# Two-block sequence model with attention, state-space layers and feed-forward layers

A Trainium2 kernel in Tile, and a series of changes to it. Each change is traced through the code, then its result is given.

The kernel runs a 1024 by 1024 activation through attention, state-space and feed-forward layers, keeping each layer's result in DRAM. Most matmul operands are split into a high and a low part, and most projections sum three products on the tensor engine in `K.A` tiles of two PSUM banks or `K.B` tiles of one. In `ssd_layer` each of four groups has ten units (two `states`, four `inputs`, four `gates`), and while one group is projected the eight token chunks of the previous group go through `within`, `heads`, `between`, `norm` and `flip` (the first chunk's `within` comes already after unit 8 of its own group), with chunk n working in `rf[n % 3]`. Tile supplies the semaphores and slots from the traced reads and writes. `turn` and `issue_after(anchor(K))` additionally queue the traced tensor-engine work behind the last tensor-engine instruction.

## The inputs

The reference program's inputs, by name, type and shape:

~~~text
x: float32 [1, 1024, 1024]
positions: int32 [1, 1024]
ab_w_in: float32 [1, 1024, 1952]
ab_conv_w: float32 [1, 4, 512]
ab_conv_b: float32 [1, 512]
ab_gate_a_w: float32 [1, 8, 64, 64]
ab_gate_a_b: float32 [1, 512]
ab_gate_x_w: float32 [1, 8, 64, 64]
ab_gate_x_b: float32 [1, 512]
ab_lambda: float32 [1, 512]
mla_q_norm: float32 [1, 256]
mla_kv_norm: float32 [1, 128]
mla_w_uq: float32 [1, 256, 768]
mla_w_ukv: float32 [1, 128, 1024]
ab_w_out: float32 [1, 1024, 1024]
ab_ln_g: float32 [1, 1024]
ab_ln_b: float32 [1, 1024]
ssd_w_in: float32 [1, 1024, 5152]
ssd_conv_w: float32 [1, 4, 3072]
ssd_conv_b: float32 [1, 3072]
ssd_dt_bias: float32 [1, 32]
ssd_a_log: float32 [1, 32]
ssd_d: float32 [1, 32]
ssd_norm: float32 [1, 2048]
ssd_w_out: float32 [1, 2048, 1024]
ssd_ln_g: float32 [1, 1024]
ssd_ln_b: float32 [1, 1024]
ffn1_pre_g_2: float32 [1, 1024]
ffn1_w_in_2: float32 [1, 1024, 5632]
ffn1_w_out_2: float32 [1, 2816, 1024]
ffn1_post_g_2: float32 [1, 1024]
mix_pre_g_2: float32 [1, 1024]
w_mix_in_2: float32 [1, 1024, 2048]
a_re_2: float32 [1, 32, 64]
a_im_2: float32 [1, 32, 64]
log_dt_2: float32 [1, 32]
b_re_2: float32 [1, 32, 64, 16]
b_im_2: float32 [1, 32, 64, 16]
c_re_2: float32 [1, 32, 16, 64]
c_im_2: float32 [1, 32, 16, 64]
d_skip_2: float32 [1, 512]
w_glu_2: float32 [1, 512, 512]
b_glu_2: float32 [1, 512]
w_mix_out_2: float32 [1, 1024, 1024]
mix_post_g_2: float32 [1, 1024]
ffn2_pre_g_2: float32 [1, 1024]
ffn2_w_in_2: float32 [1, 1024, 5632]
ffn2_w_out_2: float32 [1, 2816, 1024]
ffn2_post_g_2: float32 [1, 1024]
~~~

## The kernel

This version passes the check below. Parts that the changes do not touch are left out, as marked.

~~~python
import math
from contextlib import ExitStack, contextmanager, nullcontext
import numpy as np
import concourse.bass as bass
import concourse.tile as tile
from concourse import mybir
from concourse._compat import with_exitstack
from concourse.masks import make_identity
F32 = mybir.dt.float32
F32R = mybir.dt.float32r
I32 = mybir.dt.int32
AF = mybir.ActivationFunctionType
ALU = mybir.AluOpType
AX = mybir.AxisListType
P = 128
T = 1024
D = 1024
NT = T // P
NK = D // P
NEG = -1.0e30
SQRT2 = math.sqrt(2.0)
_PK = {}
_pk_n = 0
def _col(name, n):
    global _pk_n
    _PK[name] = (_pk_n, n)
    _pk_n += n
# ... lines 28 to 36 left out
def _pools(ctx, tc):
    K = Ctx()
    K.tc = tc
    K.nc = tc.nc
    E = mybir.EngineType
    K.pe, K.sp, K.act, K.dve, K.pool = E.PE, E.SP, E.Activation, E.DVE, E.Pool
    mk = lambda n, b, **kw: ctx.enter_context(tc.tile_pool(name=n, bufs=b, **kw))
# ... lines 44 to 60 left out
    def nm(p):
        K.n += 1
        return f"{p}{K.n}"
    K.nm = nm
    K.X = lambda dt=F32R: K.px.tile([P, 4, 1024], dt, tag="x", name=nm("x"))
    K.P2 = lambda dt=F32: K.pp.tile([P, 2, 1024], dt, tag="p", name=nm("p"))
    K.Q2 = lambda dt=F32: K.pq.tile([P, 2, 1024], dt, tag="q", name=nm("q"))
    K.R2 = lambda dt=F32: K.pr.tile([P, 2, 1024], dt, tag="r", name=nm("r"))
    K.S = lambda dt=F32: K.ps.tile([P, 1024], dt, tag="s", name=nm("s"))
    K.L = lambda dt=F32: K.pl.tile([P, 1024], dt, tag="l", name=nm("l"))
    K.A = lambda: K.pA.tile([P, 1024], F32, tag="a", name=nm("pa"))
    K.B = lambda: K.pB.tile([P, 512], F32, tag="b", name=nm("pb"))
    K.junk = lambda: K.pj.tile([P, 512], mybir.dt.bfloat16, tag="j", name=nm("j"))
    K.DR = lambda shape, dt=F32: K.pd.tile(shape, dt, tag=nm("dt"), name=nm("d"))
    def small(cols, tag, dt=F32, bufs=2):
        return K.pt.tile([P, cols], dt, tag=tag, name=nm(tag), bufs=bufs)
    K.small = small
    return K
def anchor(K, engine=None):
    for i in reversed(K.nc.cur_bb.bb.instructions):
        if i.engine == (engine or K.pe):
            return i
    return None
@contextmanager
def deferred(K, after):
    traced = K.nc.cur_bb.bb.instructions
    last = traced[-1]
    yield
    if after is None:
        return
    for i in reversed(K.nc.cur_bb.bb.instructions):
        if i is last:
            break
        if i.engine == K.sp or type(i).__name__ == "InstMemset":
            K.tc.add_manual_dep(i, after.name, mybir.DependencyInfo(
                mybir.DependencyClass.NoSync, mybir.DependencyReason.DATA), reason="deferred")
def marks(K):
    return [anchor(K, e) for e in (K.act, K.dve, K.pool)]
@contextmanager
def behind(K, ins):
    with ExitStack() as st:
        for i in ins:
            st.enter_context(K.tc.issue_after(i))
        yield
def split(K, hi, lo, src, eng=None):
    K.nc.scalar.activation(hi, src, AF.Copy)
    (eng or K.nc.vector).tensor_tensor(lo, src, hi.bitcast(F32), ALU.subtract)
def scale_rows(K, st, gain, k0, n):
    for k in range(n):
        K.nc.scalar.activation(st[:, k, :], st[:, k, :], AF.Copy, scale=col(K, gain, k0 + k))
def wload(K, src, a, b, gain=None, k0=0):
    n = a * b
    st = K.pwst.tile([P, 1024], F32, tag="wst", name=K.nm("wst"))
    hi = K.pwh.tile([P, 1024], F32R, tag="whi", name=K.nm("whi"))
    lo = K.pwl.tile([P, 1024], F32R, tag="wlo", name=K.nm("wlo"))
    K.nc.sync.dma_start(st[:, :n].rearrange("p (a b) -> p a b", a=a), src)
    if gain is not None:
        scale_rows(K, st[:, :n].rearrange("p (a b) -> p a b", a=a), gain, k0, a)
    split(K, hi[:, :n], lo[:, :n], st[:, :n])
    v = lambda t: t[:, :n].rearrange("p (a b) -> p a b", a=a)
    return v(hi), v(lo)
def kp(ap):
    return ap.rearrange("(k p) c -> p k c", p=P)
def turn(K, trace):
    with K.tc.issue_after(anchor(K)):
        trace()
def proj_list(K, ps, terms, mid=None):
    n = len(terms)
    with ExitStack() as st:
        for k, (wh, wl, xh, xl) in enumerate(terms):
            if mid is not None and k == n // 2:
                turn(K, mid)
                st.enter_context(K.tc.issue_after(anchor(K)))
            for m, (w, x) in enumerate(((wh, xh), (wh, xl), (wl, xh))):
                for h in (0, 512):
                    K.nc.tensor.matmul(ps[:, h:h + 512], w, x[:, h:h + 512],
                                       start=k == 0 and m == 0, stop=k == n - 1 and m == 2)
def proj_fm(K, ps, w, xt, nk=NK, mid=None):
    proj_list(K, ps, [(w[0][:, k, :], w[1][:, k, :], xt("h", k), xt("l", k)) for k in range(nk)], mid)
def lead(K, ws, xt):
    out = [K.A() for _ in ws]
    with K.tc.issue_after(anchor(K) if K.last is None else K.last):
        for h in (0, 512):
            for a, w in zip(out, ws):
                for k in range(NK):
                    for m, (l, r) in enumerate(((w[0], "h"), (w[0], "l"), (w[1], "h"))):
                        K.nc.tensor.matmul(a[:, h:h + 512], l[:, k, :], xt(r, k)[:, h:h + 512],
                                           start=k == 0 and m == 0, stop=k == NK - 1 and m == 2)
    return out
def transpose_tokens(K, xn, i, XT):
    for g in range(2):
        b = K.B()
        for q in range(4):
            K.nc.tensor.transpose(b[:, q * P:(q + 1) * P], xn[:, (4 * g + q) * P:(4 * g + q + 1) * P], K.ident)
        bv = b.rearrange("p (q t) -> p q t", q=4)
        hi = XT["h"][g][:, :, i * P:(i + 1) * P]
        lo = XT["l"][g][:, :, i * P:(i + 1) * P]
        split(K, hi, lo, bv)
def new_xt(K):
    XT = {"h": [K.X(), K.X()], "l": [K.X(), K.X()]}
    get = lambda s, k: XT[s][k // 4][:, k % 4, :]
    return XT, get
def col(K, name, j=0, n=1, p0=0, p1=P):
    c0, _ = _PK[name]
    return K.pk[p0:p1, c0 + j:c0 + j + n]
def exp_poly(K, out, x, r, k, ki):
    nc = K.nc
    big = 12582912.0
    nc.vector.tensor_scalar(r, x, -87.0, 87.0, ALU.max, ALU.min)
    nc.vector.tensor_scalar(k, r, 1.4426950408889634, big, ALU.mult, ALU.add)
    nc.vector.tensor_scalar(k, k, big, None, ALU.subtract)
    nc.vector.scalar_tensor_tensor(r, k, -0.693359375, r, ALU.mult, ALU.add)
    nc.vector.scalar_tensor_tensor(r, k, 2.12194440e-4, r, ALU.mult, ALU.add)
# ... lines 174 to 178 left out
def softplus(K, out, x, e, s, q, ki):
    nc = K.nc
    nc.vector.tensor_scalar(e, x, -1.0, None, ALU.mult)
    nc.vector.tensor_tensor(e, e, x, ALU.min)
    exp_poly(K, e, e, s, q, ki)
    nc.vector.tensor_scalar(s, e, 2.0, None, ALU.add)
    nc.vector.reciprocal(s, s)
    nc.vector.tensor_tensor(s, s, e, ALU.mult)
    nc.vector.tensor_tensor(q, s, s, ALU.mult)
    nc.vector.tensor_scalar(e, q, 2.0 / 17, None, ALU.mult)
    for n in (15, 13, 11, 9, 7, 5, 3):
        nc.vector.scalar_tensor_tensor(e, e, 2.0 / n, q, ALU.add, ALU.mult)
    nc.vector.scalar_tensor_tensor(e, e, 2.0, s, ALU.add, ALU.mult)
    nc.vector.scalar_tensor_tensor(out, x, 0.0, e, ALU.max, ALU.add)
def rsqrt_col(K, out, v, n, scale, eps, mul=1.0, tag="rs"):
    V = K.nc.vector
    t = K.small(3 * n, f"{tag}{n}", bufs=2 if n == 1 else 1)
    a, y, c = (t[:, j * n:(j + 1) * n] for j in range(3))
    V.tensor_scalar(a, v, scale, eps, ALU.mult, ALU.add)
    V.tensor_scalar(y.bitcast(I32), a.bitcast(I32), -0.5, 1597463007.0, ALU.mult, ALU.add)
    V.tensor_scalar(a, a, -0.5, None, ALU.mult)
    for step in range(3):
        if n == 1:
            V.scalar_tensor_tensor(c, y, a, y, ALU.mult, ALU.mult)
        else:
            V.tensor_tensor(c, y, y, ALU.mult)
            V.tensor_tensor(c, c, a, ALU.mult)
        last = step == 2
        V.scalar_tensor_tensor(out if last and mul == 1.0 else y, c, 1.5, y, ALU.add, ALU.mult)
    if mul != 1.0:
        V.tensor_scalar(out, y, mul, None, ALU.mult)
def sin_tables(K, pos, cos, sin, ang, n):
    nc = K.nc
    nc.sync.dma_start(n.bitcast(I32), pos.to_broadcast([P, T]))
    nc.vector.tensor_copy(ang, n.bitcast(I32))
    nc.vector.tensor_scalar(ang, ang, col(K, "r_freq"), None, ALU.mult)
    for _ in sin_cos(K, sin, cos, ang, n, col(K, "r_sgn")):
        pass
def _parts(*bits):
    out, rest = [], 2 * math.pi
    for b in bits:
        q = 2.0 ** (b - 1 - math.floor(math.log2(rest)))
        out.append(math.floor(rest * q) / q)
        rest -= out[-1]
    return (*out, rest)
_TURN2, _TURN3 = _parts(17), _parts(8, 12)
def reduce_2pi(K, out, ang, n, few=False):
    nc = K.nc
    big = 12582912.0
    nc.vector.tensor_scalar(n, ang, 1.0 / (2 * math.pi), big, ALU.mult, ALU.add)
    yield
    nc.vector.tensor_scalar(n, n, big, None, ALU.subtract)
    yield
    for c in _TURN2 if few else _TURN3:
        nc.vector.scalar_tensor_tensor(out, n, -c, ang, ALU.mult, ALU.add)
        ang = out
        yield
    nc.vector.tensor_scalar(out, out, 3.1415925, -3.1415925, ALU.min, ALU.max)
    yield
def sin_cos(K, sin, cos, ang, n, sgn, few=False):
    yield from reduce_2pi(K, sin, ang, n, few)
    K.nc.scalar.activation(cos, sin, AF.Abs)
    K.nc.scalar.activation(cos, cos, AF.Sin, scale=-1.0, bias=K.half_pi)
    K.nc.scalar.activation(sin, sin, AF.Sin, scale=sgn)
    yield
def conv4(K, out, src, wname, j, nm, bname, copy=False):
    nc = K.nc
    w = lambda k: col(K, wname, k * nm + j)
    raw = src
    if copy:
        raw = K.pwl.tile([P, 1024], F32, tag="wlo", name=K.nm("raw"))
        nc.scalar.activation(raw, src, AF.Copy)
    nc.scalar.activation(out, src, AF.Identity, bias=col(K, bname, j), scale=w(3))
    for s in (1, 2, 3):
        nc.vector.scalar_tensor_tensor(out[:, s:], raw[:, :T - s], w(3 - s), out[:, s:], ALU.mult, ALU.add)
def attention(K, qb_passes, table, scale, vt, out, p0, ring, chunks):
    nc = K.nc
    st = K.small(24, "ast", bufs=3)
    low, tot, rec = (st[:, 8 * n:8 * n + 8] for n in range(3))
    for j in range(4):
# ... lines 259 to 261 left out
        for u in range(2):
            qb = 2 * j + u
            kend = (qb + 1) * P
            if j > 1 or u == 0:
                a = K.A()
            av = a if j > 1 else a[:, 512 * u:512 * u + 512]
            ps = qb_passes(qb)
            for h in range(0, kend, 512):
                e = min(kend, h + 512)
                for m, (lt, rt) in enumerate(ps):
                    nc.tensor.matmul(av[:, h:e], lt, rt[:, h:e], start=m == 0, stop=m == len(ps) - 1)
            s = ring(kend)
            sm.append(s)
            off = 896 - P * qb
            nc.vector.tensor_tensor_reduce(
                s, av[:, :kend], table[:, off:off + kend], -scale, 3.0e38, ALU.add, ALU.min, low[:, qb:qb + 1])
            nc.scalar.activation(s, s, AF.Exp, bias=low[:, qb:qb + 1], scale=-1.0, accum_out=tot[:, qb:qb + 1])
        o = K.B()
        for k0 in range(0, n, 2):
# ... lines 281 to 303 left out
def layer_a(K, I, XT, get):
# ... lines 305 to 358 left out
    rst = {}
    def low(c0, nt, name, scale):
        raws = []
        rq = K.Q2()
# ... lines 363 to 407 left out
    nc.sync.dma_start(kr_d[1][0:32, :], krl[0:32].bitcast(F32))
    def gate(m):
        a = K.A()
        proj_fm(K, a, wload(K, w_in[:, :, 512 + m * P:512 + (m + 1) * P], NK, P), get)
        sg = K.S()
        nc.scalar.activation(sg, a, AF.Silu)
        if m < 4:
            nc.vector.tensor_tensor(sg, sg, hs[m], ALU.mult)
            nc.sync.dma_start(ydram[m], sg)
        else:
            nc.sync.dma_start(gdram[m - 4], sg)
# ... lines 419 to 422 left out
    def qproj(c0):
        a = K.A()
        proj_list(K, a, [(wq[k][0][:, 0, c0:c0 + P], wq[k][1][:, 0, c0:c0 + P], cq[k][:, 0, :], cq[k][:, 1, :]) for k in range(2)])
        return a
# ... lines 427 to 431 left out
    def rotary(r):
        t1, t2 = K.S(), K.S()
        nc.vector.tensor_tensor(t1, qproj(512 + r * P), cs[:, 0, :], ALU.mult)
        nc.vector.tensor_tensor(t2, qproj(768 + r * P), cs[:, 1, :], ALU.mult)
        nc.vector.tensor_tensor(t1, t1, t2, ALU.add)
        stash(K, t1, qr_d[r], K.P2)
    def nope(p):
        stash(K, qproj(p * P), qk_d[p][0], K.P2)
        b = K.A()
        proj_list(K, b, [(wkv[0][:, 0, p * P:(p + 1) * P], wkv[1][:, 0, p * P:(p + 1) * P], ckv[0][:, 0, :], ckv[0][:, 1, :])])
        stash(K, b, qk_d[p][1], K.P2)
# ... lines 443 to 446 left out
    V = lambda i: vt[i // 2][:, i % 2, :].rearrange("p (h d) -> p h d", h=8)
# ... lines 448 to 457 left out
    def take(i, ps, x=None):
        if ps is None:
            x = K.L()
            nc.sync.dma_start(x, I["x"][i * P:(i + 1) * P, :])
            return x
        nc.vector.scalar_tensor_tensor(x, x, SQRT2, ps, ALU.mult, ALU.add)
        return x
# ... lines 465 to 479 left out
            def passes(qb):
                q = slice(qb * P, (qb + 1) * P)
                return [(Qh[:, q], Kh), (Qh[:, q], Kl), (Ql[:, q], Kh)]
# ... lines 483 to 490 left out
    def __init__(self, K, n):
        self.t = [K.X(F32) for _ in range(n)]
        self.v = [t.rearrange("p a b -> p (a b)") for t in self.t]
        self.i, self.c = 0, 0
    def __call__(self, n):
        if self.c + n > 4096:
            self.i, self.c = (self.i + 1) % len(self.t), 0
        c, self.c = self.c, self.c + n
        return self.v[self.i][:, c:c + n]
class Chunks:
    def __init__(self, K):
        self.t = [K.P2(F32R) for _ in range(4)]
        self.n = 0
    def __call__(self):
        self.n += 1
        t = self.t[self.n // 2 % 4][:, self.n % 2, :]
        return t[:, 0:512], t[:, 512:1024]
def spill_pair(K):
    return [K.DR([P, T]) for _ in range(2)]
def stash(K, src, dram, mk=None):
    if mk is None:
        hi, lo = K.L(F32R), K.L(F32R)
    else:
        t = mk(F32R)
        hi, lo = t[:, 0, :], t[:, 1, :]
    split(K, hi, lo, src)
    K.nc.sync.dma_start(dram[0], hi.bitcast(F32))
    K.nc.sync.dma_start(dram[1], lo.bitcast(F32))
def layernorm(K, z, g, b, pool=False):
    nc = K.nc
    t = K.small(16, "lnt", bufs=3)
    for h in range(2):
        nc.vector.bn_stats(t[:, 6 * h:6 * h + 6], z[:, 512 * h:512 * h + 512])
    nc.vector.bn_aggr(t[:, 12:14], t[:, 0:12].rearrange("p (a b) -> p a b", a=2))
    rsqrt_col(K, t[:, 14:15], t[:, 13:14], 1, 1.0, 1e-5, tag="rl")
    nc.vector.scalar_tensor_tensor(t[:, 15:16], t[:, 12:13], -1.0, t[:, 14:15], ALU.mult, ALU.mult)
    nc.scalar.activation(z, z, AF.Identity, bias=t[:, 15:16], scale=t[:, 14:15])
    (nc.gpsimd if pool else nc.vector).tensor_tensor(z, z, g, ALU.mult)
    nc.gpsimd.tensor_tensor(z, z, b, ALU.add)
def out_tile(K, ps, w, yv, n, at=0, mid=None):
    with ExitStack() as st:
        for k in range(n):
            if mid is not None and k == at:
                turn(K, mid)
                st.enter_context(K.tc.issue_after(anchor(K)))
            yh, yl = yv(k)
            for m, (l, r) in enumerate(((yh, w[k][0]), (yh, w[k][1]), (yl, w[k][0]))):
                for h in (0, 512):
                    K.nc.tensor.matmul(ps[:, h:h + 512], l, r[:, h:h + 512],
                                       start=k == 0 and m == 0, stop=k == n - 1 and m == 2)
def stream_rows(K, dram, k0, i, y=None, tail=None, n=4):
    if y is None:
        y = K.S(F32R)
    m = n * P
    raw = y[:, m:2 * m].bitcast(F32)
    n1 = n if tail is None else n - 1
    c = slice(0, n1 * P)
    K.nc.sync.dma_start(raw[:, c].rearrange("p (k t) -> p k t", k=n1),
                        dram[k0:k0 + n1, :, i * P:(i + 1) * P].rearrange("k p t -> p k t"))
    split(K, y[:, c], y[:, m:m + n1 * P], raw[:, c])
    if tail is not None:
        split(K, y[:, n1 * P:m], y[:, m + n1 * P:2 * m], tail[:, i * P:(i + 1) * P])
    return [(y[:, k * P:(k + 1) * P], y[:, m + k * P:m + (k + 1) * P]) for k in range(n)]
def rows_of(w_out, k):
    return w_out[k * P:(k + 1) * P, :].unsqueeze(1)
def wrow(K, w_out, k):
    h, l = wload(K, rows_of(w_out, k), 1, 1024)
    return h[:, 0, :], l[:, 0, :]
def early(K, w_out, rows, ydram, zd, take):
    n = len(rows)
    w = [wrow(K, w_out, k) for k in rows]
    an = [anchor(K)] * 2
    def step(i):
        with deferred(K, an[i]):
            yv = stream_rows(K, ydram, rows[0], i, n=n)
            src = take(i, None)
        a = K.A()
        out_tile(K, a, w, lambda k: yv[k], n)
        an.append(anchor(K))
        K.nc.sync.dma_start(zd[i * P:(i + 1) * P, :], take(i, a, src))
    return step
def wrow_in(K, w_out, k, t):
    st = K.pwst.tile([P, 1024], F32, tag="wst", name=K.nm("wst"))
    K.nc.sync.dma_start(st, w_out[k * P:(k + 1) * P, :])
    split(K, t[:, 0, :], t[:, 1, :], st)
    return t[:, 0, :], t[:, 1, :]
def layer_a_out(K, I, ydram, zd, x1, XT):
# ... lines 578 to 586 left out
    for i in range(NT):
# ... lines 588 to 595 left out
        a = K.A()
        out_tile(K, a, w, lambda k: yv[k], 6)
        an.append(anchor(K))
        nc.vector.tensor_tensor(z, zl, a, ALU.add)
        layernorm(K, z, g, b)
        nc.sync.dma_start(x1[i * P:(i + 1) * P, :], z)
        transpose_tokens(K, z, i, XT)
    K.last = an[-1]
def setup(K, I):
    nc = K.nc
    K.ident = K.cp.tile([P, P], F32, tag="ident", name="ident")
    make_identity(nc, K.ident)
    K.ones = K.cp.tile([P, 1], F32, tag="ones", name="ones")
    nc.vector.memset(K.ones, 1.0)
    K.half_pi = K.cp.tile([P, 1], F32, tag="half_pi", name="half_pi")
    nc.vector.memset(K.half_pi, math.pi / 2)
    K.pk = K.cp.tile([P, _pk_n], F32, tag="pk", name="pk")
    nc.sync.dma_start(K.pk, I["pk"])
def ssd_layer(K, I, get, yd, out):
# ... lines 615 to 617 left out
    sf = sc.rearrange("p a b -> p (a b)")
    dtT, csT, w2T, ecs, cdb = (sf[:, 256 * j:256 * j + 256] for j in range(5))
    tri = sf[:, 1280:1408]
    dsk = sf[:, 1408:1440]
# ... lines 622 to 630 left out
    for j in range(4):
        nc.scalar.activation(cs[32 * j:32 * j + 32], a[32 * j:32 * j + 32, 256 * j:256 * j + 256], AF.Identity,
                             bias=col(K, "s_small", 0)[32 * j:32 * j + 32])
    softplus(K, dt, cs, e, s, q, ki.bitcast(I32))
    an = K.small(8, "an", bufs=1)
    exp_poly(K, an[:, 0:1], col(K, "s_small", 1), an[:, 1:2], an[:, 2:3], an[:, 3:4].bitcast(I32))
    nc.vector.tensor_scalar(e, dt, an[:, 0:1], -1.0, ALU.mult, ALU.mult)
    nc.vector.memset(on, 1.0)
    nc.vector.memset(on[:, 0:1], 0.0)
    nc.vector.memset(on[:, 128:129], 0.0)
    nc.vector.tensor_tensor_scan(cs, on, e, 0.0, ALU.mult, ALU.add)
    cs_d = K.DR([32, T])
    for j in range(4):
        nc.sync.dma_start(cs_d[:, 256 * j:256 * j + 256], cs[32 * j:32 * j + 32])
    for c in range(2):
        sl = slice(128 * c, 128 * c + 128)
        nc.scalar.activation(w2[:, sl], cs[:, sl], AF.Exp, bias=cs[:, 128 * c + 127:128 * c + 128], scale=-1.0)
    nc.vector.tensor_tensor(w2, w2, dt, ALU.mult)
    def steps():
        b, b2 = K.B(), K.B()
        for c in range(2):
            sl = slice(128 * c, 128 * c + 128)
            nc.tensor.transpose(b[:, 128 * c:128 * c + 128], dt[:, sl], K.ident)
            nc.tensor.transpose(b[:, 256 + 128 * c:384 + 128 * c], cs[:, sl], K.ident)
            nc.tensor.transpose(b2[:, 128 * c:128 * c + 128], w2[:, sl], K.ident)
        nc.vector.tensor_copy(sf[:, 0:512], b)
        nc.vector.tensor_copy(w2T, b2[:, 0:256])
        nc.tensor.matmul(b2[:, 256:512], sel, csT, start=True, stop=True)
        nc.scalar.activation(ecs, csT, AF.Exp)
        nc.scalar.activation(cdb, b2[:, 256:512], AF.Exp)
    sz_d = [K.DR([T, 512]) for _ in range(4)]
    rf = [t.rearrange("p a b -> p (a b)") for t in (K.R2(), K.R2(), K.P2())]
    hv = lambda t: t.rearrange("p (h d) -> p h d", h=8)
    groups, held = {}, {}
    def column(c0, mid=None):
        a = K.A()
        proj_fm(K, a, wload(K, w_in[:, :, c0:c0 + P], NK, P), get, mid=mid)
        return a
    def units(g):
        S = groups[g] = Ctx()
        S.fs = []
        def states(j, mid):
            c0, cj = ((4096 + g * P, 16 + g), (4608 + g * P, 20 + g))[j]
            if j == 0:
                S.bc = K.Q2()
            a = first if (g, j) == (0, 0) else column(c0, mid)
            conv4(K, S.bc[:, j, :], a, "s_conv_w", cj, 24, "s_conv_b", copy=True)
            nc.scalar.activation(S.bc[:, j, :], S.bc[:, j, :], AF.Silu)
        def inputs(m, mid):
            a = column(2048 + g * 512 + m * P, mid)
            f = K.L()
            conv4(K, f, a, "s_conv_w", 4 * g + m, 24, "s_conv_b", copy=True)
            nc.scalar.activation(f, f, AF.Silu)
            S.fs.append(f)
        def gates(hf, h, mid):
            if h == 0:
                c0 = g * 512 + hf * 256
                S.w = [wload(K, w_in[:, 4 * k:4 * k + 4, c0:c0 + 256], 4, 256) for k in range(2)]
            a = K.A()
            def quarters(qs):
                for q in qs:
                    o = a[:, q * 256:q * 256 + 256]
                    tk = slice((4 * h + q) * P, (4 * h + q + 1) * P)
                    for k in range(NK):
                        wh, wl = (S.w[k // 4][m][:, k % 4, :] for m in range(2))
                        xh, xl = get("h", k)[:, tk], get("l", k)[:, tk]
                        nc.tensor.matmul(o, xh, wh, start=k == 0, stop=False)
                        nc.tensor.matmul(o, xh, wl, start=False, stop=False)
                        nc.tensor.matmul(o, xl, wh, start=False, stop=k == NK - 1)
            quarters((0, 1))
            if mid is not None:
                turn(K, mid)
            turn(K, lambda: quarters((2, 3)))
            z = K.L()
            nc.scalar.activation(z, a, AF.Silu)
            nc.sync.dma_start(sz_d[g][4 * h * P:4 * h * P + 512, hf * 256:hf * 256 + 256].rearrange("(q p) c -> p q c", p=P),
                              z.rearrange("p (q c) -> p q c", q=4))
        return ([lambda mid, j=j: states(j, mid) for j in range(2)] + [lambda mid, m=m: inputs(m, mid) for m in range(4)]
                + [lambda mid, hf=hf, h=h: gates(hf, h, mid) for hf in range(2) for h in range(2)])
    def tokens(g, m):
        S = groups[g]
        if m == 0:
            mk = K.Q2 if g % 2 else K.P2
            S.xs = [mk().rearrange("p a (b c) -> p (a b) c", b=2) for _ in range(2)]
        b = K.A()
        for q in range(8):
            nc.tensor.transpose(b[:, q * P:(q + 1) * P], S.fs[m][:, q * P:(q + 1) * P], K.ident)
        for h in range(2):
            nc.scalar.activation(S.xs[h][:, :, m * P:(m + 1) * P],
                                 b[:, 512 * h:512 * h + 512].rearrange("p (q t) -> p q t", q=4), AF.Copy)
    def cols(g, c):
        k0 = (c % 2) * 128 + (c // 2) * 32 + 8 * g
        return lambda t, n: t[:, k0:k0 + 8].unsqueeze(2).to_broadcast([P, 8, n])
    def within(n):
        g, c = divmod(n, 8)
        per_head = cols(g, c)
        bc = groups[g].bc
        Bc, Cc = bc[:, 0, c * P:(c + 1) * P], bc[:, 1, c * P:(c + 1) * P]
        X = groups[g].xs[c // 4][:, c % 4, :]
        r = rf[n % 3]
        xdt, xw, y, cbm, bt = r[:, 0:512], r[:, 512:1024], r[:, 1024:1536], r[:, 1536:1664], r[:, 1664:1792]
        m = K.S()
        mv = m.rearrange("p (h l) -> p h l", h=8)
        nc.sync.dma_start(mv, cs_d[8 * g:8 * g + 8, c * P:(c + 1) * P].partition_broadcast(P))
        nc.gpsimd.tensor_tensor(mv, mv, per_head(csT, P), ALU.subtract)
        nc.vector.tensor_scalar(m, m, 0.0, None, ALU.min)
        nc.scalar.activation(m, m, AF.Exp)
        b = K.B()
        nc.tensor.matmul(b[:, 0:128], Bc, Cc, start=True, stop=True)
        nc.tensor.transpose(b[:, 128:256], Bc, K.ident)
        nc.vector.tensor_tensor(cbm, b[:, 0:128], tri, ALU.mult)
        nc.scalar.activation(bt, b[:, 128:256], AF.Copy)
        nc.gpsimd.tensor_tensor(hv(xdt), hv(X), per_head(dtT, 64), ALU.mult)
        nc.gpsimd.tensor_tensor(hv(y), hv(X), dsk[:, 8 * g:8 * g + 8].unsqueeze(2).to_broadcast([P, 8, 64]), ALU.mult)
        nc.gpsimd.tensor_tensor(hv(xw), hv(X), per_head(w2T, 64), ALU.mult)
        nc.vector.tensor_tensor(mv, mv, cbm.unsqueeze(1).to_broadcast([P, 8, P]), ALU.mult)
        held[n] = mv, Cc, xdt, xw, y, bt
    def heads(n):
        mv, _, xdt, _, y, _ = held[n]
        yo = K.B()
        for h in range(8):
            nc.tensor.matmul(yo[:, 64 * h:64 * h + 64], mv[:, h, :], xdt[:, 64 * h:64 * h + 64], start=True, stop=True)
        nc.vector.tensor_tensor(y, yo, y, ALU.add)
    def between(n):
        g, c = divmod(n, 8)
        per_head = cols(g, c)
        _, Cc, xdt, xw, y, bt = held[n]
        if c:
            yp = K.B()
            nc.tensor.matmul(yp, Cc, prev, start=True, stop=True)
            nc.vector.tensor_tensor(hv(xdt), hv(yp), per_head(ecs, 64), ALU.mult)
            nc.vector.tensor_tensor(y, y, xdt, ALU.add)
        if c < 7:
            st = K.B()
            nc.tensor.matmul(st, bt, xw, start=True, stop=True)
            if c:
                nc.vector.tensor_tensor(hv(prev), hv(prev), per_head(cdb, 64), ALU.mult)
                nc.vector.tensor_tensor(prev, prev, st, ALU.add)
            else:
                nc.vector.tensor_copy(prev, st)
        nc.sync.dma_start(xw, sz_d[g][c * P:(c + 1) * P, :])
    def norm(n):
        _, _, xdt, sz, y, _ = held[n]
        nc.vector.tensor_tensor(y, y, sz, ALU.mult)
        t = K.small(2, "yss", bufs=3)
        nc.scalar.activation(xdt, y, AF.Square, accum_out=t[:, 0:1])
        rsqrt_col(K, t[:, 1:2], t[:, 0:1], 1, 1.0 / 512, 1e-6)
        nc.scalar.activation(y, y, AF.Copy, scale=t[:, 1:2])
    def flip(n):
        g, c = divmod(n, 8)
        _, _, _, xw, y, _ = held.pop(n)
        yt = K.B()
        for q in range(4):
            nc.tensor.transpose(yt[:, q * P:(q + 1) * P], y[:, q * P:(q + 1) * P], K.ident)
        nc.scalar.activation(xw, yt, AF.Copy)
        nc.sync.dma_start(yd[4 * g:4 * g + 4, :, c * P:(c + 1) * P].rearrange("m p t -> p m t"),
                          xw.rearrange("p (m t) -> p m t", m=4))
    def chunk(n):
        heads(n)
        between(n)
        if n % 8 < 7:
            within(n + 1)
        if n % 8:
            norm(n - 1)
    for g in range(4):
        for i, unit in enumerate(units(g)):
            n = 8 * g - 8 + i
            mid = (lambda n=n: flip(n - 2)) if g and i > 1 else None
            with K.tc.issue_after(anchor(K)) if g + i else nullcontext():
                unit(mid)
            if g == 0 and i == 4:
                turn(K, steps)
            if g and i < 8:
                turn(K, lambda: chunk(n))
            if 3 <= i < 7:
                turn(K, lambda: tokens(g, i - 3))
            if g and i == 8:
                norm(n - 1)
            if i == 8:
                turn(K, lambda: within(8 * g))
    out.prepare()
    for i in range(NT):
        turn(K, lambda: out.early(i, (lambda: flip(22 + i)) if i > 1 else None))
        turn(K, lambda: chunk(24 + i))
    norm(31)
    return flip
class SsdOut:
    def __init__(self, K, I, yd, x1, x2, ops):
        self.K, self.I, self.yd, self.x1, self.x2, self.ops = K, I, yd, x1, x2, ops
        self.zd = K.DR([T, D])
        self.w = {}
    def fill(self, k, h=None, l=None):
        K, nc = self.K, self.K.nc
        st = K.pwst.tile([P, 1024], F32, tag="wst", name=K.nm("wst"))
        if h is None:
            h = K.pwh.tile([P, 1024], F32R, tag="whi", name=K.nm("whi"))
            l = K.pwl.tile([P, 1024], F32R, tag="wlo", name=K.nm("wlo"))
        nc.sync.dma_start(st, self.I["s_w_out"][k * P:(k + 1) * P, :])
        g = col(K, "s_norm", k)
        nc.scalar.activation(h, st, AF.Copy, scale=g)
        nc.vector.scalar_tensor_tensor(l, st, g, h.bitcast(F32), ALU.mult, ALU.subtract)
        self.w[k] = (h, l)
    def half(self, i):
        return self.yh[:, 512 * (i % 2):512 * (i % 2) + 512]
    def prepare(self):
        K = self.K
        self.an = [anchor(K)] * 2
        xw = [K.X() for _ in range(4)]
        for k in (8, 9):
            self.fill(k)
        for k in range(8):
            self.fill(k, xw[k // 4][:, k % 4, :], xw[2 + k // 4][:, k % 4, :])
        for k in (10, 11):
            self.fill(k)
        self.ys, self.yh = K.Q2(F32R), K.L(F32R)
    def early(self, i, mid=None):
        K, nc = self.K, self.K.nc
        a = K.A()
        with deferred(K, self.an[i]):
            x = K.L()
            nc.sync.dma_start(x, self.x1[i * P:(i + 1) * P, :])
            yv = dict(zip((8, 9), stream_rows(K, self.yd, 8, i, self.half(i), n=2)))
            for g in (0, 1):
                yv.update(zip(range(4 * g, 4 * g + 4), stream_rows(K, self.yd, 4 * g, i, self.ys[:, g, :])))
        rows = (8, 9, *range(8))
        out_tile(K, a, [self.w[k] for k in rows], lambda k: yv[rows[k]], 10, 5, mid)
        self.an.append(anchor(K))
        nc.vector.scalar_tensor_tensor(x, x, SQRT2, a, ALU.mult, ALU.add)
        nc.sync.dma_start(self.zd[i * P:(i + 1) * P, :], x)
    def rest(self, flip):
        K, I, nc, w, ops = self.K, self.I, self.K.nc, self.w, self.ops
        for k in range(14, 16):
            t = K.P2(F32R)
            self.fill(k, t[:, 0, :], t[:, 1, :])
        for k in range(12, 14):
            self.fill(k)
        order = (10, 11, 14, 15, 12, 13)
        g, b, junk = K.L(), K.L(), K.junk()
        with deferred(K, self.an[-1]):
# ... lines 870 to 873 left out
        for i in range(NT):
            if i % 2 == 0:
                zt = K.P2()
            z = zt[:, i % 2, :]
            a = K.A()
            with deferred(K, an[i]):
                yv = dict(zip((10, 11), stream_rows(K, self.yd, 10, i, self.half(i), n=2)))
                yv.update(zip(range(12, 16), stream_rows(K, self.yd, 12, i)))
                nc.sync.dma_start(z, self.zd[i * P:(i + 1) * P, :])
            out_tile(K, a, [w[k] for k in order], lambda k: yv[order[k]], 6, 3, (lambda: flip(30 + i)) if i < 2 else None)
            an.append(anchor(K))
            nc.vector.tensor_tensor(z, z, a, ALU.add)
            layernorm(K, z, g, b, i < 6)
            nc.sync.dma_start(self.x2[i * P:(i + 1) * P, :], z)
            pre_norm(K, z, z, junk)
            if i % 2:
                ops.build(zt[:, 0, :], z, i // 2)
            K.m.append(marks(K))
        K.last = an[-1]
        K.m = K.m[3::4]
def square_sum(K, t, x, junk):
    n = junk.shape[1]
    for h in range(1024 // n):
        K.nc.scalar.activation(junk, x[:, n * h:n * h + n], AF.Square, accum_out=t[:, h:h + 1])
    if n < 1024:
        K.nc.vector.tensor_tensor(t[:, 0:1], t[:, 0:1], t[:, 1:2], ALU.add)
def pre_norm(K, x, out, junk=None):
    t = K.small(3, "pns", bufs=3)
    square_sum(K, t, x, out if junk is None else junk)
    rsqrt_col(K, t[:, 2:3], t[:, 0:1], 1, 1.0 / D, 1e-6, tag="rp")
    K.nc.scalar.activation(out, x, AF.Copy, scale=t[:, 2:3])
def post_norm(K, y, x, row, mul, junk, pool=False):
    t = K.small(3, "pon", bufs=3)
    square_sum(K, t, y, junk)
    rsqrt_col(K, t[:, 2:3], t[:, 0:1], 1, 1.0 / D, 1e-6, mul, "ro")
    K.nc.vector.scalar_tensor_tensor(y, y, t[:, 2:3], row, ALU.mult, ALU.mult)
    (K.nc.gpsimd if pool else K.nc.vector).tensor_tensor(x, x, y, ALU.add)
class Ops:
    def __init__(self, K):
        self.K, self.v = K, None
    def alloc(self):
        K = self.K
        f = lambda t: t.rearrange("p a b -> p (a b)")
        q = lambda t: t.rearrange("p (k t) -> p k t", k=4)
        self.v = {}
        for n in ("T1", "T2", "T4", "B22"):
            x = f(K.X())
            self.v[n] = (q(x[:, 0:2048]), q(x[:, 2048:4096]))
        for n, mk in (("B11", K.R2), ("B21", K.Q2), ("T3", K.Q2)):
            self.v[n] = (q(f(mk(F32R))), q(f(mk(F32R))))
    def __call__(self, n, c0=0, c1=512):
        return tuple(t[:, :, c0:c1] for t in self.v[n])
    def build(self, xe, xo, j):
        K = self.K
# ... lines 928 to 931 left out
        for x, names in ((xe, ("B11", "B21")), (xo, ("B12", "B22"))):
            for g, n in enumerate(names):
                b = bank[n] = K.B()
                for q in range(4):
                    nc.tensor.transpose(b[:, q * P:(q + 1) * P], x[:, (4 * g + q) * P:(4 * g + q + 1) * P], K.ident)
        T = {"B12": xe[:, 0:512], "T1": xe[:, 512:1024], "T2": xo[:, 0:512], "T3": xo[:, 512:1024], "T4": xe[:, 0:512]}
        V = nc.vector
        nc.scalar.activation(T["B12"], bank["B12"], AF.Copy)
        q4 = lambda t: t.rearrange("p (q t) -> p q t", q=4)
        def put(n):
            hi, lo = (t[:, :, j * P:(j + 1) * P] for t in self.v[n])
            if n in bank:
                split(K, hi, lo, q4(bank[n]))
            else:
                split(K, hi, lo, q4(T[n]), nc.gpsimd if j < 3 else None)
        V.tensor_tensor(T["T1"], T["B12"], bank["B11"], ALU.subtract)
        put("B11")
        V.tensor_tensor(T["T3"], bank["B22"], T["B12"], ALU.subtract)
        V.tensor_tensor(T["T2"], bank["B22"], T["T1"], ALU.subtract)
        put("T2")
        put("T1")
        V.tensor_tensor(T["T4"], T["T2"], bank["B21"], ALU.subtract)
        put("B21")
        put("B22")
        put("T3")
        put("T4")
N_HID = 22
WINO = (("P1", "A11", "B11"), ("P6", "S2", "T2"), ("P5", "S1", "T1"), ("P2", "A12", "B21"),
        ("P7", "S3", "T3"), ("P4", "A22", "T4"), ("P3", "S4", "B22"))
def ffn(K, w_in, w_out, ops, xin, gain, post_g, done, extra=None):
    nc = K.nc
    V = nc.vector
    G = nc.gpsimd.tensor_tensor
# ... lines 965 to 967 left out
    def weights(t):
        st = []
        for c0 in (0, 2816):
            s = K.pwst.tile([P, 1024], F32, tag="wst", name=K.nm("wst"))
# ... lines 972 to 984 left out
        for src, names in ((st[0], ("A11", "A12")), (s12, ("S1", "S2")), (s34, ("S3", "S4")), (a22, ("A22",))):
            n = 512 * len(names)
            hi = K.pwh.tile([P, 1024], F32R, tag="whi", name=K.nm("whi"))
            lo = K.pwl.tile([P, 1024], F32R, tag="wlo", name=K.nm("wlo"))
# ... lines 989 to 993 left out
    def tick(n=1):
        if extra is not None and t:
            for _ in range(n):
                with deferred(K, anchor(K)):
                    next(extra, None)
# ... lines 999 to 1052 left out
    C = lambda q, j: acc[j][:, quarter[q][0], quarter[q][1]:quarter[q][1] + 512]
    def banks(onb):
        if onb:
            return [K.B() for _ in range(4)]
        a, b = K.A(), K.A()
        return [t[:, c:c + 512] for t in (a, b) for c in (0, 512)]
    def block(f0, tiles, flip):
        n = len(tiles)
        R = []
# ... lines 1062 to 1078 left out
        def product(bank, ha, wb):
            for c, r in enumerate(R):
                th = K.pwh.tile([P, 1024], F32R, tag="whi", name=K.nm("whi"))
                tw = K.pwl.tile([P, 1024], F32R, tag="wlo", name=K.nm("wlo"))
                for t, src in ((th, ha(r)), (tw, wb(r))):
                    split(K, t[:, 0:512], t[:, 512:1024], src)
                for j in range(4):
                    o = j * P
                    for m, (a, b) in enumerate(((0, 0), (0, 512), (512, 0))):
                        nc.tensor.matmul(bank[j], th[:, a + o:a + o + P], tw[:, b:b + 512],
                                         start=c + m == 0, stop=c == n - 1 and m == 2)
        def scratch(r):
            t = K.S()[:, 0:512]
            G(t, r["B22"], r["B11"], ALU.subtract)
            return t
# ... lines 1094 to 1145 left out
    X = lambda: (lambda x: (x[:, 0:2, :], x[:, 2:4, :]))(K.X(F32))
# ... lines 1147 to 1177 left out
def s5_prep(K, I):
    nc = K.nc
    V = nc.vector
    R = K.P2().rearrange("p a b -> p (a b)")
# ... lines 1182 to 1186 left out
    K.rho = K.cp.tile([P, 32], F32, tag="rho", name="rho")
# ... lines 1188 to 1261 left out
    O = K.s5
# ... lines 1263 to 1267 left out
    over = lambda a: a.unsqueeze(2).to_broadcast([P, 4, 8, 16])
    def power(A, k0, blk, q, down=False):
        c0 = (1024 if A is Ar else 1312) + 32 * k0
        v = R[:, c0:c0 + 256].rearrange("p (k g) -> p g k", k=8)[:, 8 * blk + q:8 * blk + q + 4]
        return (v[:, :, ::-1] if down else v).unsqueeze(3).to_broadcast([P, 4, 8, 16])
# ... lines 1273 to 1335 left out
def s5_block(K, blk, u_d, U):
    nc = K.nc
    V = nc.vector
    O = K.s5
# ... lines 1340 to 1346 left out
    G = [slice(g * P, (g + 1) * P) for g in range(8)]
    top, bot = slice(0, 64), slice(64, 128)
    for h in range(2):
# ... lines 1350 to 1353 left out
        H = slice(512 * h, 512 * h + 512)
# ... lines 1355 to 1378 left out
def mix_layer(K, I, get, ydram):
# ... lines 1380 to 1385 left out
    U = [ub[b // 2][:, b % 2, :] for b in range(4)]
# ... lines 1387 to 1399 left out
    V = lambda i: vt[i // 2][:, i % 2, :].rearrange("p (h d) -> p h d", h=8)
# ... lines 1401 to 1439 left out
    def take(i, ps, z=None):
        if ps is None:
            return K.pwst.tile([P, 1024], F32, tag="wst", name=K.nm("wst"))
        nc.scalar.activation(z, ps, AF.Copy)
        return z
# ... lines 1445 to 1461 left out
            def passes(qb):
                q = st[:, 0, qb * P:(qb + 1) * P]
                return [(q, st[:, 1, :]), (q, st[:, 2, :])]
# ... lines 1465 to 1502 left out
def _fm(a, n):
    return np.asarray(a, np.float32).reshape(n, P).T
def layout(v):
# ... lines 1506 to 1546 left out
    o["s5_a"] = np.concatenate(
        [two(v["a_re_2"][0]), two(v["a_im_2"][0]), np.tile(v["log_dt_2"][0][None, :], (P, 1))], axis=1)
# ... lines 1549 to 1561 left out
    def put(name, a):
        c0, n = _PK[name]
        pk[:a.shape[0], c0:c0 + n] = a
# ... lines 1565 to 1574 left out
    put("s_small", np.stack([np.tile(v[n][0], 4) for n in ("ssd_dt_bias", "ssd_a_log", "ssd_d")], axis=1))
# ... lines 1576 to 1586 left out
    def __init__(self, K):
        self.K, self.XT = K, None
    def __getitem__(self, s):
        if self.XT is None:
            self.XT, self.get = new_xt(self.K)
        return self.XT[s]
@with_exitstack
def tile_two_blocks(ctx, tc, I, out):
    K = _pools(ctx, tc)
# ... lines 1596 to 1600 left out
    XT = _Late(K)
# ... lines 1602 to 1606 left out
    XT = _Late(K)
    def done(i, x, y):
        nc.sync.dma_start(x3[i * P:(i + 1) * P, :], x)
        pre_norm(K, x, y)
        transpose_tokens(K, y, i, XT)
# ... lines 1612 to 1615 left out
    mix_out(K, I, ydram, zd, x3, x4, ops)
    def last(i, x, y):
        nc.sync.dma_start(out[0, i * P:(i + 1) * P, :], x)
    ffn(K, I["ffn2_w_in"], I["ffn2_w_out"], ops, x4, "ffn2", I["ffn2_post_g"], last)
_OUTS = [((1, 1024, 1024), "float32")]
def kernel(**inputs):
# ... lines 1622 to 1625 left out
    for name, a in layout(inputs).items():
        arrays[f"in_{name}_dram"] = a
        args[name] = nc.dram_tensor(f"in_{name}_dram", a.shape, mybir.dt.from_np(a.dtype), kind="ExternalInput").ap()
    outs = []
    for i, (shape, dtype) in enumerate(_OUTS):
        dt = mybir.dt.from_np(np.dtype(dtype))
        outs.append(nc.dram_tensor(f"out_{i}_dram", shape, dt, kind="ExternalOutput").ap())
# ... lines 1633 to 1637 left out
~~~

## The check

Each version is built for the chip and then run in the instruction-level simulator with its race detector on. The run must end, and the outputs must be finite and agree with the reference within bounds. A version can fail by a data race (a PSUM bank conflict among them), a semaphore race, a deadlock, NaN or inf, wrong values, a read of memory that it has not written, or a refusal by the build. The simulator fills memory that was never written with NaN and refuses most reads of bytes that still belong to an earlier tile. Tile gives a tile its slot at its first write; tiles of one tag take their slots in the order in which the code first writes them, while other ready work may be reordered; a deadlock over slots is found when the kernel is built.

## Change 1, to the kernel above

~~~diff
--- before.py
+++ after.py
@@ -712,12 +712,11 @@
         if m == 0:
             mk = K.Q2 if g % 2 else K.P2
             S.xs = [mk().rearrange("p a (b c) -> p (a b) c", b=2) for _ in range(2)]
-        b = K.A()
-        for q in range(8):
-            nc.tensor.transpose(b[:, q * P:(q + 1) * P], S.fs[m][:, q * P:(q + 1) * P], K.ident)
         for h in range(2):
-            nc.scalar.activation(S.xs[h][:, :, m * P:(m + 1) * P],
-                                 b[:, 512 * h:512 * h + 512].rearrange("p (q t) -> p q t", q=4), AF.Copy)
+            b = K.B()
+            for q in range(4):
+                nc.tensor.transpose(b[:, q * P:(q + 1) * P], S.fs[m][:, (4 * h + q) * P:(4 * h + q + 1) * P], K.ident)
+            nc.scalar.activation(S.xs[h][:, :, m * P:(m + 1) * P], b.rearrange("p (q t) -> p q t", q=4), AF.Copy)
     def cols(g, c):
         k0 = (c % 2) * 128 + (c // 2) * 32 + 8 * g
         return lambda t, n: t[:, k0:k0 + 8].unsqueeze(2).to_broadcast([P, 8, n])
@@ -768,10 +767,17 @@
                 nc.vector.tensor_tensor(prev, prev, st, ALU.add)
             else:
                 nc.vector.tensor_copy(prev, st)
-        nc.sync.dma_start(xw, sz_d[g][c * P:(c + 1) * P, :])
+    def gate(n):
+        held["z"] = [rf[(2 * n + h) % 3][:, 1792:2048] for h in range(2)]
+        for h, z in enumerate(held["z"]):
+            nc.sync.dma_start(z, sz_d[n // 8][n % 8 * P:(n % 8 + 1) * P, 256 * h:256 * h + 256])
     def norm(n):
-        _, _, xdt, sz, y, _ = held[n]
-        nc.vector.tensor_tensor(y, y, sz, ALU.mult)
+        _, _, xdt, _, y, _ = held[n]
+        for h, z in enumerate(held["z"]):
+            yh = y[:, 256 * h:256 * h + 256]
+            nc.vector.tensor_tensor(yh, yh, z, ALU.mult)
+        if n % 8 < 7:
+            gate(n + 1)
         t = K.small(2, "yss", bufs=3)
         nc.scalar.activation(xdt, y, AF.Square, accum_out=t[:, 0:1])
         rsqrt_col(K, t[:, 1:2], t[:, 0:1], 1, 1.0 / 512, 1e-6)
@@ -790,30 +796,30 @@
         between(n)
         if n % 8 < 7:
             within(n + 1)
-        if n % 8:
-            norm(n - 1)
+        norm(n)
     for g in range(4):
+        def middle(i):
+            if g and i > 1:
+                flip(8 * g - 10 + i)
+            if 4 <= i < 8:
+                tokens(g, i - 4)
         for i, unit in enumerate(units(g)):
-            n = 8 * g - 8 + i
-            mid = (lambda n=n: flip(n - 2)) if g and i > 1 else None
             with K.tc.issue_after(anchor(K)) if g + i else nullcontext():
-                unit(mid)
+                unit((lambda: middle(i)) if i > 1 + 2 * (not g) and (g or i < 8) else None)
             if g == 0 and i == 4:
                 turn(K, steps)
             if g and i < 8:
-                turn(K, lambda: chunk(n))
-            if 3 <= i < 7:
-                turn(K, lambda: tokens(g, i - 3))
-            if g and i == 8:
-                norm(n - 1)
+                turn(K, lambda: chunk(8 * g - 8 + i))
             if i == 8:
+                if g == 3:
+                    out.ahead()
                 turn(K, lambda: within(8 * g))
+        gate(8 * g)
     out.prepare()
     for i in range(NT):
-        turn(K, lambda: out.early(i, (lambda: flip(22 + i)) if i > 1 else None))
         turn(K, lambda: chunk(24 + i))
-    norm(31)
-    return flip
+        turn(K, lambda: out.early(i, (lambda: flip(23 + i)) if i else None))
+    return lambda: flip(31)
 class SsdOut:
     def __init__(self, K, I, yd, x1, x2, ops):
         self.K, self.I, self.yd, self.x1, self.x2, self.ops = K, I, yd, x1, x2, ops
@@ -832,12 +838,13 @@
         self.w[k] = (h, l)
     def half(self, i):
         return self.yh[:, 512 * (i % 2):512 * (i % 2) + 512]
+    def ahead(self):
+        for k in (8, 9):
+            self.fill(k)
     def prepare(self):
         K = self.K
         self.an = [anchor(K)] * 2
         xw = [K.X() for _ in range(4)]
-        for k in (8, 9):
-            self.fill(k)
         for k in range(8):
             self.fill(k, xw[k // 4][:, k % 4, :], xw[2 + k // 4][:, k % 4, :])
         for k in (10, 11):
@@ -880,7 +887,7 @@
                 yv = dict(zip((10, 11), stream_rows(K, self.yd, 10, i, self.half(i), n=2)))
                 yv.update(zip(range(12, 16), stream_rows(K, self.yd, 12, i)))
                 nc.sync.dma_start(z, self.zd[i * P:(i + 1) * P, :])
-            out_tile(K, a, [w[k] for k in order], lambda k: yv[order[k]], 6, 3, (lambda: flip(30 + i)) if i < 2 else None)
+            out_tile(K, a, [w[k] for k in order], lambda k: yv[order[k]], 6, 3, flip if i == 0 else None)
             an.append(anchor(K))
             nc.vector.tensor_tensor(z, z, a, ALU.add)
             layernorm(K, z, g, b, i < 6)
~~~

The change moves `tokens` onto `K.B` tiles inside the units, loads gates through a new `gate` into spare `rf` columns, runs `norm(n)` in its own chunk, shifts `flip` and adds `out.ahead`. Two things are to be checked: whether `held["z"]` keeps chunk n's rows of `sz_d` until `norm(n)` has read them, and whether `flip(n)` always precedes the `within(n + 3)` that reuses `rf[n % 3]`.

`gate(n)` writes columns 1792:2048 of `rf[2n % 3]` and `rf[(2n + 1) % 3]`, while `within` hands out 0:1792 only. `gate(n + 1)` targets tiles (2n + 2) % 3 and 2n % 3, so its second half overwrites chunk n's first half. It is traced in `norm(n)` below both multiplies that read `z`, and Tile orders that write behind those reads. At n % 8 == 7 it is skipped, and `gate(8 * g)` follows the four `gates` units that stored `sz_d[g]`. The rows stay until read.

With N = 8g - 8 + i, unit i traces for i > 1 `flip(N - 2)` before `chunk(N)` traces `within(N + 1)`, three chunks on; for i = 0 and 1, units 8 and 9 of group g - 1 have traced it wherever N is above 1. `within(8 * g)` follows unit 8, and unit 7 flipped 8g - 3. In the last loop `early(i - 1)` flips 22 + i before `within(25 + i)`; units 8 and 9 of group 3 supply 22 and 23. Each flip comes first.

`out.ahead()` holds two `whi` and two `wlo` tiles beside the two of each in `S.w`, four of each, the number that `rest` keeps for rows 10 to 13 through its loop.

Verdict: it passes the check.

Result: the version passed the check.

## Change 2, on top of change 1

~~~diff
--- before.py
+++ after.py
@@ -193,20 +193,25 @@
 def rsqrt_col(K, out, v, n, scale, eps, mul=1.0, tag="rs"):
     V = K.nc.vector
     t = K.small(3 * n, f"{tag}{n}", bufs=2 if n == 1 else 1)
-    a, y, c = (t[:, j * n:(j + 1) * n] for j in range(3))
-    V.tensor_scalar(a, v, scale, eps, ALU.mult, ALU.add)
-    V.tensor_scalar(y.bitcast(I32), a.bitcast(I32), -0.5, 1597463007.0, ALU.mult, ALU.add)
-    V.tensor_scalar(a, a, -0.5, None, ALU.mult)
-    for step in range(3):
-        if n == 1:
-            V.scalar_tensor_tensor(c, y, a, y, ALU.mult, ALU.mult)
-        else:
+    h, y, c = (t[:, j * n:(j + 1) * n] for j in range(3))
+    k = 1.5 ** 0.2
+    f = -0.5 / (mul * mul)
+    V.tensor_scalar(h, v, scale * f, eps * f, ALU.mult, ALU.add)
+    magic = 1597463007.0 - 2.0 ** 30 - 2.0 ** 22 + 2.0 ** 23 * math.log2(k) / 3
+    V.tensor_scalar(y.bitcast(I32), h.bitcast(I32), -0.5, magic, ALU.mult, ALU.add)
+    if n == 1:
+        step = lambda o, i, a, b: V.tensor_scalar(o, i, a, b, ALU.add, ALU.mult)
+        square = lambda: V.tensor_scalar(c, y, y, h, ALU.mult, ALU.mult)
+    else:
+        step = lambda o, i, a, b: V.scalar_tensor_tensor(o, i, a, b, ALU.add, ALU.mult)
+        def square():
             V.tensor_tensor(c, y, y, ALU.mult)
-            V.tensor_tensor(c, c, a, ALU.mult)
-        last = step == 2
-        V.scalar_tensor_tensor(out if last and mul == 1.0 else y, c, 1.5, y, ALU.add, ALU.mult)
-    if mul != 1.0:
-        V.tensor_scalar(out, y, mul, None, ALU.mult)
+            V.tensor_tensor(c, c, h, ALU.mult)
+    square()
+    step(y, c, 1.5 * k ** (2.0 / 3), y)
+    square()
+    step(h, c, k ** 2 * 5.0 / 3, c)
+    step(out, h, k ** 4 * 1.25, y)
 def sin_tables(K, pos, cos, sin, ang, n):
     nc = K.nc
     nc.sync.dma_start(n.bitcast(I32), pos.to_broadcast([P, T]))
@@ -661,7 +666,7 @@
     sz_d = [K.DR([T, 512]) for _ in range(4)]
     rf = [t.rearrange("p a b -> p (a b)") for t in (K.R2(), K.R2(), K.P2())]
     hv = lambda t: t.rearrange("p (h d) -> p h d", h=8)
-    groups, held = {}, {}
+    groups, held, rows = {}, {}, {}
     def column(c0, mid=None):
         a = K.A()
         proj_fm(K, a, wload(K, w_in[:, :, c0:c0 + P], NK, P), get, mid=mid)
@@ -703,7 +708,7 @@
             turn(K, lambda: quarters((2, 3)))
             z = K.L()
             nc.scalar.activation(z, a, AF.Silu)
-            nc.sync.dma_start(sz_d[g][4 * h * P:4 * h * P + 512, hf * 256:hf * 256 + 256].rearrange("(q p) c -> p q c", p=P),
+            nc.scalar.dma_start(sz_d[g][4 * h * P:4 * h * P + 512, hf * 256:hf * 256 + 256].rearrange("(q p) c -> p q c", p=P),
                               z.rearrange("p (q c) -> p q c", q=4))
         return ([lambda mid, j=j: states(j, mid) for j in range(2)] + [lambda mid, m=m: inputs(m, mid) for m in range(4)]
                 + [lambda mid, hf=hf, h=h: gates(hf, h, mid) for hf in range(2) for h in range(2)])
@@ -720,6 +725,10 @@
     def cols(g, c):
         k0 = (c % 2) * 128 + (c // 2) * 32 + 8 * g
         return lambda t, n: t[:, k0:k0 + 8].unsqueeze(2).to_broadcast([P, 8, n])
+    def decays(n):
+        g, c = divmod(n, 8)
+        mv = rows[n] = K.S().rearrange("p (h l) -> p h l", h=8)
+        nc.sync.dma_start(mv, cs_d[8 * g:8 * g + 8, c * P:(c + 1) * P].partition_broadcast(P))
     def within(n):
         g, c = divmod(n, 8)
         per_head = cols(g, c)
@@ -728,11 +737,11 @@
         X = groups[g].xs[c // 4][:, c % 4, :]
         r = rf[n % 3]
         xdt, xw, y, cbm, bt = r[:, 0:512], r[:, 512:1024], r[:, 1024:1536], r[:, 1536:1664], r[:, 1664:1792]
-        m = K.S()
-        mv = m.rearrange("p (h l) -> p h l", h=8)
-        nc.sync.dma_start(mv, cs_d[8 * g:8 * g + 8, c * P:(c + 1) * P].partition_broadcast(P))
-        nc.gpsimd.tensor_tensor(mv, mv, per_head(csT, P), ALU.subtract)
-        nc.vector.tensor_scalar(m, m, 0.0, None, ALU.min)
+        mv = rows.pop(n)
+        m = mv.rearrange("p h l -> p (h l)")
+        k0 = (c % 2) * 128 + (c // 2) * 32 + 8 * g
+        for h in range(8):
+            nc.vector.tensor_scalar(mv[:, h, :], mv[:, h, :], csT[:, k0 + h:k0 + h + 1], 0.0, ALU.subtract, ALU.min)
         nc.scalar.activation(m, m, AF.Exp)
         b = K.B()
         nc.tensor.matmul(b[:, 0:128], Bc, Cc, start=True, stop=True)
@@ -789,14 +798,18 @@
         for q in range(4):
             nc.tensor.transpose(yt[:, q * P:(q + 1) * P], y[:, q * P:(q + 1) * P], K.ident)
         nc.scalar.activation(xw, yt, AF.Copy)
-        nc.sync.dma_start(yd[4 * g:4 * g + 4, :, c * P:(c + 1) * P].rearrange("m p t -> p m t"),
+        nc.scalar.dma_start(yd[4 * g:4 * g + 4, :, c * P:(c + 1) * P].rearrange("m p t -> p m t"),
                           xw.rearrange("p (m t) -> p m t", m=4))
     def chunk(n):
         heads(n)
+        if n < 30:
+            decays(n + 2)
         between(n)
         if n % 8 < 7:
             within(n + 1)
         norm(n)
+    decays(0)
+    decays(1)
     for g in range(4):
         def middle(i):
             if g and i > 1:
~~~

The change rewrites `rsqrt_col` with two folded steps, loads decay rows early through `decays`, subtracts `csT` per head on the vector engine and moves two stores to the scalar queue. Two things are to be checked: whether the new constants still yield `mul / sqrt(v * scale + eps)`, and whether each `rows[n]` gets a `K.S` slot and is filled with its chunk's rows before `within(n)` uses it.

Write A for (v·scale + eps) / mul². `h` is -A/2, so its bits read as an integer are -2^31 + bits(A) - 2^23. Times -0.5 this adds 2^30 + 2^22, which `magic` takes off again, leaving the usual guess times about k^(1/3). The first `step` factors as k^(2/3)·(1.5 - A·y²/2) times k^(1/3)·y, one Newton step scaled by k. With u = A·y² of the unscaled value, the last two steps give k^5·(u²/4 - 5u/6 + 5/4)·y. Since k^5 = 1.5, that is (15 - 10u + 3u²)/8·y, the third-order step. For positive `mul` the result is mul / sqrt(v·scale + eps).

`rotary` keeps `t1` and `t2` live together, so tag `s` has at least two slots. `decays(0)` and `decays(1)` take two; `decays(n + 2)` is traced right after `heads(n)`, the last reader of `rows[n]`, leaving only n + 1 live, and nothing else in these loops takes a `K.S` tile. From n = 2 on, `rows[n]` is therefore loaded in `chunk(n - 2)`, before `within(n)` pops it. It reads `cs_d` after the four stores that fill it, and Tile orders the subtraction behind the load.

Verdict: it passes the check.

Result: the version passed the check.

## Change 3, to the kernel above

~~~diff
--- before.py
+++ after.py
@@ -712,12 +712,11 @@
         if m == 0:
             mk = K.Q2 if g % 2 else K.P2
             S.xs = [mk().rearrange("p a (b c) -> p (a b) c", b=2) for _ in range(2)]
-        b = K.A()
-        for q in range(8):
-            nc.tensor.transpose(b[:, q * P:(q + 1) * P], S.fs[m][:, q * P:(q + 1) * P], K.ident)
         for h in range(2):
-            nc.scalar.activation(S.xs[h][:, :, m * P:(m + 1) * P],
-                                 b[:, 512 * h:512 * h + 512].rearrange("p (q t) -> p q t", q=4), AF.Copy)
+            b = K.B()
+            for q in range(4):
+                nc.tensor.transpose(b[:, q * P:(q + 1) * P], S.fs[m][:, (4 * h + q) * P:(4 * h + q + 1) * P], K.ident)
+            nc.scalar.activation(S.xs[h][:, :, m * P:(m + 1) * P], b.rearrange("p (q t) -> p q t", q=4), AF.Copy)
     def cols(g, c):
         k0 = (c % 2) * 128 + (c // 2) * 32 + 8 * g
         return lambda t, n: t[:, k0:k0 + 8].unsqueeze(2).to_broadcast([P, 8, n])
~~~

The change makes `tokens` transpose each half of `S.fs[m]` into its own `K.B` tile in place of one `K.A` tile for both. Two things are to be checked: whether each half lands in the same columns of `S.xs[h]` as before, and whether both `K.B` tiles get slots and give them back without waiting on work ordered behind them.

`S.xs[h]` is a [P, 4, 512] view, and `within` reads chunk c from `S.xs[c // 4][:, c % 4, :]`. The removed code put token block q at `b[:, q * P:(q + 1) * P]` and copied columns 512h to 512h + 511, so slot q of `S.xs[h]` held block 4h + q. The new loop transposes block `4 * h + q` into columns q·128 of a 512-column tile, and `b.rearrange("p (q t) -> p q t", q=4)` copies slot q to slot q. Column range `m * P:(m + 1) * P` is untouched, so every element has the same place.

Four 128-column fp32 transposes fill one 2 KiB bank, and nothing accumulates there. Each `b` has one reader, the `AF.Copy` traced right after its transposes, so the two tiles need not be open together. That copy writes `S.xs[h]`, whose `K.P2` or `K.Q2` tiles are first written at the same place in the trace and in the same order as before. The `K.B` tiles of `steps`, `flip`, `heads`, `between` and `within` also have their readers inside the same function. No slot waits on later work.

Verdict: it passes the check.

Result: the version passed the check.
